# Transformer block with gated linear attention, pooling, cross-attention and a gated FFN

A Trainium2 kernel in Tile, and a series of changes to it. Each change is traced through the code, then its result is given.

The kernel runs one block over 256 tokens of width 2048. Every weight unit goes by sync DMA into "raw" tiles, and ScalarE and VectorE split it into a rounded part ("wh") and a remainder ("wl"). TensorE then accumulates three products per block in a PSUM tile of tag "mm" (of tag "aux" for the third va head), while norms, scores and other small products use tag "aux". `W.get` splits two units ahead of the one in use, activations share the 4 KiB "u" slots of pool big, and `main` with its `after` table interleaves the attention and pooling steps with the projection tiles. Tracked reads and writes on tiles order the engines, slots pass on after a tile's last access, and `behind` and `in_order` only add issue order on one engine.

## The inputs

The reference program's inputs, by name, type and shape:

~~~text
x: float32 [1, 256, 2048]
mem: float32 [1, 256, 2048]
g_mix: float32 [1, 2048]
w_in: float32 [1, 2048, 8208]
w_a2: float32 [1, 16, 512]
b_a: float32 [1, 512]
g_gla: float32 [1, 1024]
w_pool: float32 [1, 4, 256, 256]
pool_scale: float32 [1, 1024]
w_branch: float32 [1, 2048, 2048]
w_out: float32 [1, 2048, 2048]
g_cross: float32 [1, 2048]
g_mem: float32 [1, 2048]
w_cq: float32 [1, 2048, 2048]
w_ckv: float32 [1, 2048, 4096]
w_co: float32 [1, 2048, 2048]
g_ffn: float32 [1, 2048]
w_up: float32 [1, 2048, 11264]
conv_w: float32 [1, 3, 11264]
conv_b: float32 [1, 11264]
w_down: float32 [1, 5632, 2048]
g_final: float32 [2048]
~~~

## The kernel

This version passes the check below.

~~~python
from contextlib import ExitStack
import concourse.bass as bass
import concourse.tile as tile
from concourse import mybir
from concourse._compat import with_exitstack
F32 = mybir.dt.float32
F32R = mybir.dt.float32r
U32 = mybir.dt.uint32
AF = mybir.ActivationFunctionType
ALU = mybir.AluOpType
AX = mybir.AxisListType
P = 128
T = 256
D = 2048
NC = D // P
M = 256
EPS = 1e-6
HEADS = 4
FF_TILES = 44
THIRDS = ((0, 16), (16, 32), (32, 44))
ORDER = []
for _j in range(FF_TILES):
    ORDER.append(("up", _j))
    for _n, (_a, _b) in enumerate(THIRDS):
        if _j == min(_b, FF_TILES - 1):
            ORDER.append(("down", _n))
V_MIX, V_CROSS, V_MEM, V_FFN, V_FINAL = 0, 16, 32, 48, 64
V_BA, V_GLA, V_POOL = 80, 84, 92
V_CB, V_CW = 100, 188
V_ALL = V_CW + 264
WINDOWS = (2, 4, 8, 16)
LEVELS = (1, 2, 4, 8, 16, 32, 64)
N_MASK = 1 + len(LEVELS)
LOOK = 3
class Weights:
    def __init__(self, nc, raw, parts):
        self.nc, self.raw, self.parts = nc, raw, parts
        self.todo, self.made, self.loaded, self.at = [], {}, {}, 0
    def plan(self, aps):
        first = len(self.todo)
        self.todo += aps
        return first
    def load_pieces(self, i, n):
        ap = self.todo[i]
        half, step = ap.shape[1] // 2, ap.shape[1] // n
        raws = [self.raw.tile([P, half], F32, tag="raw", name=f"raw{i}_{h}", padded_shape=[P, 1040]) for h in range(2)]
        self.loaded[i] = raws
        def load(j):
            at = j * step
            self.nc.sync.dma_start(raws[at // half][:, at % half : at % half + step], ap[:, at : at + step])
        return [lambda j=j: load(j) for j in range(n)]
    def load(self, i):
        if i < len(self.todo) and i not in self.loaded:
            for piece in self.load_pieces(i, 2):
                piece()
    def pieces(self, i, n):
        self.load(i)
        raws = self.loaded.pop(i)
        half = raws[0].shape[1]
        step = 2 * half // n
        out = []
        for h in range(2):
            hi = self.parts.tile([P, half], F32R, tag="wh", name=f"wh{i}_{h}", padded_shape=[P, 1040])
            lo = self.parts.tile([P, half], F32R, tag="wl", name=f"wl{i}_{h}", padded_shape=[P, 1040])
            out.append((hi, lo))
        self.made[i] = out
        def make(j):
            h, at = j * step // half, j * step % half
            s = slice(at, at + step)
            src, hi, lo = raws[h][:, s], out[h][0][:, s], out[h][1][:, s]
            return self.nc.scalar.copy(hi, src), self.nc.vector.tensor_sub(lo, src, hi.bitcast(F32))
        return [lambda j=j: make(j) for j in range(n)]
    def split(self, i):
        if i >= len(self.todo) or i in self.made:
            return
        for make in self.pieces(i, 2):
            make()
    def get(self, i):
        for j in range(i, i + LOOK):
            self.split(j)
        return self.made.pop(i)
class Act:
    def __init__(self, pool, n, name):
        self.tiles = [pool.tile([P, 2, 512], F32R, tag="u", name=f"{name}{i}") for i in range((n + 1) // 2)]
    def both(self, c):
        return self.tiles[c // 2][:, c % 2, :]
    def hi(self, c):
        return self.tiles[c // 2][:, c % 2, 0:T]
    def lo(self, c):
        return self.tiles[c // 2][:, c % 2, T : 2 * T]
@with_exitstack
def block(ctx, tc, xT, memT, vecs, masks, wa2, wpool, w_va, w_in, w_branch, w_out, w_ckv_k, w_ckv_v, w_cq, w_co, w_up, w_down, out):
    nc = tc.nc
    PS = bass.MemoryType.PSUM
    const = ctx.enter_context(tc.tile_pool(name="const", bufs=1))
    raw = ctx.enter_context(tc.tile_pool(name="raw", bufs=6))
    parts = ctx.enter_context(tc.tile_pool(name="parts", bufs=5))
    big = ctx.enter_context(tc.tile_pool(name="big", bufs=29))
    sm = ctx.enter_context(tc.tile_pool(name="sm", bufs=2))
    mm = ctx.enter_context(tc.tile_pool(name="mm", bufs=4, space=PS))
    aux = ctx.enter_context(tc.tile_pool(name="aux", bufs=4, space=PS))
    W = Weights(nc, raw, parts)
    def flat(ap):
        return ap.rearrange("p k m -> p (k m)")
    va0 = W.plan([flat(w_va[h][:, 8 * j : 8 * j + 8, :]) for h in range(HEADS) for j in range(2)])
    in0 = W.plan([flat(w_in[m]) for m in range(56)])
    br0 = W.plan([flat(w_branch[m]) for m in range(NC)])
    out0 = W.plan([flat(w_out[m]) for m in range(NC)])
    ck0 = W.plan([flat(w_ckv_k[m]) for m in range(NC)])
    cv0 = W.plan([flat(w_ckv_v[g][:, 4 * j : 4 * j + 4, :]) for g in range(4) for j in range(4)])
    cq0 = W.plan([flat(w_cq[m]) for m in range(NC)])
    co0 = W.plan([flat(w_co[m]) for m in range(NC)])
    up0, down0 = {}, {}
    for kind, i in ORDER:
        if kind == "up":
            up0[i] = W.plan([flat(w_up[i + g * FF_TILES]) for g in range(2)])
        else:
            a, b = THIRDS[i]
            down0[i] = W.plan([flat(w_down[m][:, a:b, :]) for m in range(NC)])
    x = [big.tile([P, 4, T], F32, tag="u", name=f"x{i}") for i in range(4)]
    def xc(c):
        return x[c // 4][:, c % 4, :]
    vec = const.tile([P, V_ALL], F32, name="vec")
    nc.sync.dma_start(vec[:, 0:V_CB], vecs[:, 0:V_CB])
    def load_x(i):
        nc.sync.dma_start(x[i // 2][:, 2 * (i % 2) : 2 * (i % 2) + 2, :], xT[:, 2 * i : 2 * i + 2, :])
    for i, piece in enumerate(W.load_pieces(va0, 4) + W.load_pieces(va0 + 1, 4)):
        load_x(i)
        piece()
    nc.sync.dma_start(vec[:, V_CB:], vecs[:, V_CB:])
    eps_t = const.tile([P, 1], F32, name="eps_t")
    nc.vector.memset(eps_t, EPS)
    ones = const.tile([P, P], F32, name="ones")
    ident = const.tile([P, P], F32, name="ident")
    nc.vector.memset(ones, 1.0)
    scrap = const.tile([P, 1], F32, name="scrap")
    nc.scalar.activation(scrap, eps_t, AF.Square)
    def col(base, c):
        return vec[:, base + c : base + c + 1]
    pe = {}
    def behind(f, *args):
        with tc.issue_after(pe["last"].ins):
            return f(*args)
    def in_order(made, f):
        with ExitStack() as stack:
            for ins in made or ():
                stack.enter_context(tc.issue_after(ins.ins))
            return f()
    def split_gain(src, act, c, base):
        return (
            nc.scalar.activation(act.hi(c), src, AF.Identity, scale=col(base, c)),
            nc.vector.scalar_tensor_tensor(act.lo(c), src, col(base, c), act.hi(c).bitcast(F32), ALU.mult, ALU.subtract),
        )
    def split_plain(src, act, c):
        nc.scalar.copy(act.hi(c), src)
        nc.vector.tensor_sub(act.lo(c), src, act.hi(c).bitcast(F32))
    class Sum:
        def __init__(self, name, eng=None):
            self.acc = sm.tile([P, T], F32, tag="acc", name=f"acc_{name}", bufs=2)
            self.n, self.name, self.eng = 0, name, eng or nc.vector
        def square(self, src):
            sq = sm.tile([P, T], F32, tag="sq", name=f"sq_{self.name}_{self.n}", bufs=3)
            return sq, nc.scalar.activation(sq, src, AF.Square)
        def add(self, src):
            self.n += 1
            if self.n == 1:
                nc.scalar.activation(self.acc, src, AF.Square)
                return
            sq, a = self.square(src)
            return a, self.eng.tensor_add(self.acc, self.acc, sq)
        def cols(self, extra=None):
            ps = aux.tile([P, 2], F32, tag="aux", name=f"cps_{self.name}")
            for t in range(2):
                s = slice(t * P, (t + 1) * P)
                nc.tensor.matmul(ps[:, t : t + 1], lhsT=self.acc[:, s], rhs=ones[:, 0:1], start=True, stop=extra is None)
                if extra is not None:
                    nc.tensor.matmul(ps[:, t : t + 1], lhsT=extra[:, s], rhs=ones[:, 0:1], start=False, stop=True)
            v, y, z, r = (const.tile([P, 2], F32, name=f"rc{i}_{self.name}") for i in range(4))
            nc.vector.tensor_scalar(v, ps, 1.0 / D, EPS, ALU.mult, ALU.add)
            nc.scalar.activation(y, v, AF.Sqrt)
            nc.vector.reciprocal(y, y)
            nc.vector.tensor_mul(z, y, y)
            nc.vector.scalar_tensor_tensor(z, z, -0.5, v, ALU.mult, ALU.mult)
            nc.vector.scalar_tensor_tensor(r, z, 1.5, y, ALU.add, ALU.mult)
            return r
        def rows(self, rc, keep=True):
            ps = aux.tile([P, T], F32, tag="aux", name=f"rps_{self.name}")
            diag = sm.tile([P, T], F32, tag="sq", name=f"diag_{self.name}", bufs=3)
            for t in range(2):
                s = slice(t * P, (t + 1) * P)
                nc.vector.tensor_scalar(diag[:, s], ident, rc[:, t : t + 1], None, ALU.mult)
            nc.tensor.matmul(ps, lhsT=ones, rhs=diag, start=True, stop=True)
            if not keep:
                return ps
            r = const.tile([P, T], F32, tag="rB", name=f"rB_{self.name}", bufs=2)
            nc.vector.tensor_copy(r, ps)
            return r
    def rsqrt(r, s, scale, n, name):
        t1 = big.tile([P, 2, n], F32, tag="u", name=f"t1_{name}")
        t2 = big.tile([P, n], F32, tag="u", name=f"t2_{name}")
        v, y, z = t1[:, 0, :], t1[:, 1, :], t2
        nc.scalar.activation(y, s, AF.Ln, bias=eps_t, scale=scale)
        nc.vector.tensor_scalar(v, s, scale, EPS, ALU.mult, ALU.add)
        nc.scalar.activation(y, y, AF.Exp, scale=-0.5)
        nc.vector.tensor_mul(z, y, y)
        nc.vector.scalar_tensor_tensor(z, z, -0.5, v, ALU.mult, ALU.mult)
        nc.vector.scalar_tensor_tensor(r, z, 1.5, y, ALU.add, ALU.mult)
    def gemm(unit, act, name, n=NC):
        ps = mm.tile([P, 2 * T], F32, tag="mm", name=f"ps_{name}")
        products(ps, terms(W.get(unit), act, n))
        return ps
    def terms(wps, act, n):
        return [(wps[2 * k // n], k % (n // 2), act, k) for k in range(n)]
    def products(ps, terms, first=True, last=True):
        for i, ((hi, lo), k, act, c) in enumerate(terms):
            f = first and i == 0
            l = last and i == len(terms) - 1
            wh, wl = hi[:, k * P : (k + 1) * P], lo[:, k * P : (k + 1) * P]
            if f:
                nc.tensor.matmul(ps, lhsT=wh, rhs=act.both(c), start=True, stop=l, skip_group_check=True)
            pe["last"] = nc.tensor.matmul(ps[:, 0:T], lhsT=wl, rhs=act.hi(c), start=False, stop=l, skip_group_check=True)
            if not f:
                pe["last"] = nc.tensor.matmul(ps, lhsT=wh, rhs=act.both(c), start=False, stop=l, skip_group_check=True)
    def start_pair(units, act, name, n=NC, between=()):
        wps = [W.get(u) for u in units]
        pss = [mm.tile([P, 2 * T], F32, tag="mm", name=f"ps_{name}{i}") for i in range(2)]
        for half in range(2):
            for i in range(2):
                products(pss[i], terms(wps[i], act, n)[half * n // 2 : (half + 1) * n // 2], first=half == 0, last=half == 1)
                for f in between[2 * half + i : 2 * half + i + 1]:
                    behind(f)
        return pss
    def total(ps, name):
        t = sm.tile([P, T], F32, tag="ev", name=f"ev_{name}", bufs=3)
        nc.scalar.copy(t, ps[:, T : 2 * T])
        u = sm.tile([P, T], F32, tag="eu", name=f"eu_{name}", bufs=3)
        nc.vector.tensor_add(u, ps[:, 0:T], t)
        return u
    h = Act(big, NC, "h")
    ones_ps = aux.tile([P, P], F32, tag="aux", name="warm")
    for i in range(8):
        nc.tensor.matmul(ones_ps, lhsT=ones, rhs=ones, start=True, stop=True)
    s_mix, s_mix2 = Sum("mix"), Sum("mix2", nc.gpsimd)
    first = W.pieces(va0, 4) + W.pieces(va0 + 1, 4)
    made = None
    for i in range(8):
        for c in (2 * i, 2 * i + 1):
            made = in_order(made, lambda: split_gain(xc(c), h, c, V_MIX))
        made = in_order(made, first[i])
    todo = iter(range(NC))
    for i in (2, 3):
        for piece in W.pieces(va0 + i, 2):
            made = in_order(made, piece)
            for n in range((i - 1) * 2):
                in_order(made, lambda: (s_mix, s_mix2)[n % 2].add(xc(next(todo))))
    for c in todo:
        in_order(made, lambda: (s_mix, s_mix2)[c % 2].add(xc(c)))
    def const_loads():
        nc.sync.dma_start(mask, masks[:, 0 : N_MASK * P].rearrange("p (n i) -> p n i", i=P))
        nc.vector.tensor_copy(ident, mask[:, 0, :])
        nc.sync.dma_start(wa, wa2)
        for t in range(16):
            nc.gpsimd.memset(inv_f[:, t : t + 1], 1.0 / (t + 1))
    mask = big.tile([P, N_MASK, P], U32, tag="u", name="mask")
    wa = big.tile([16, 512], F32, tag="u", name="wa")
    inv_f = const.tile([P, 16], F32, name="inv_f")
    v = [big.tile([P, HEADS, T], F32, tag="u", name=f"v{t}") for t in range(2)]
    a_sb = const.tile([P, 2, 16], F32, name="a_sb")
    va_ps = {}
    def va_unit(hd, j):
        if j == 0:
            va_ps[hd] = [(aux.tile if hd == 2 else mm.tile)([P, 260], F32, tag="aux" if hd == 2 else "mm", name=f"va{hd}_{t}") for t in range(2)]
        wps = W.get(va0 + 2 * hd + j)
        for k in range(8):
            hi, lo = wps[k // 4]
            wh, wl = hi[:, (k % 4) * 260 : (k % 4 + 1) * 260], lo[:, (k % 4) * 260 : (k % 4 + 1) * 260]
            c = 8 * j + k
            for t in range(2):
                ps = va_ps[hd][t]
                xh, xl = h.hi(c)[:, t * P : (t + 1) * P], h.lo(c)[:, t * P : (t + 1) * P]
                nc.tensor.matmul(ps, lhsT=xh, rhs=wh, start=c == 0, stop=False)
                nc.tensor.matmul(ps, lhsT=xh, rhs=wl, start=False, stop=False)
                pe["last"] = nc.tensor.matmul(ps, lhsT=xl, rhs=wh, start=False, stop=c == NC - 1)
    def va_out(hd):
        for t in range(2):
            ps, r = va_ps[hd][t], rc[:, t : t + 1]
            nc.scalar.activation(v[t][:, hd, :], ps[:, 0:T], AF.Identity, scale=r)
            nc.vector.tensor_scalar(a_sb[:, t, 4 * hd : 4 * hd + 4], ps[:, T : T + 4], r, None, ALU.mult)
    for hd in range(HEADS):
        for j in range(2):
            va_unit(hd, j)
            if (hd, j) == (0, 1):
                const_loads()
            if (hd, j) == (1, 1):
                nc.vector.tensor_add(s_mix.acc, s_mix.acc, s_mix2.acc)
            if (hd, j) == (2, 0):
                rc = behind(s_mix.cols)
                for g in range(2):
                    va_out(g)
            if (hd, j) == (3, 0):
                rB = behind(s_mix.rows, rc)
        if hd > 1:
            va_out(hd)
    rr = [big.tile([P, 4, T], F32, tag="u", name=f"rr{i}") for i in range(2)]
    gates = [big.tile([P, 2, 2, T], F32, tag="u", name=f"g{i}") for i in range(8)]
    kq = [big.tile([P, HEADS, T], F32, tag="u", name=f"kq{i}") for i in range(2)]
    k_t, q_t = kq
    og, op = Act(big, 8, "og"), Act(big, 8, "op")
    gla = {}
    def tile_k(hd):
        u = total(gemm(in0 + hd, h, f"k{hd}"), f"k{hd}")
        nc.vector.tensor_mul(k_t[:, hd, :], u, rB)
    def tile_q(hd):
        u = total(gemm(in0 + 4 + hd, h, f"q{hd}"), f"q{hd}")
        nc.vector.scalar_tensor_tensor(q_t[:, hd, :], u, P ** -0.5, rB, ALU.mult, ALU.mult)
    def tile_r(c):
        u = total(gemm(in0 + 8 + c, h, f"r{c}"), f"r{c}")
        nc.vector.scalar_tensor_tensor(u, u, 0.5, rB, ALU.mult, ALU.mult)
        r_c = rr[c // 4][:, c % 4, :]
        nc.scalar.activation(r_c, u, AF.Tanh)
        nc.vector.scalar_tensor_tensor(r_c, r_c, 1.0, u, ALU.add, ALU.mult)
    def tile_p(g, n):
        if n == 0:
            gla["pt", g] = big.tile([P, 2, 16 + T], F32, tag="u", name=f"pt{g}")
            nc.gpsimd.memset(gla["pt", g][:, :, 0:16], 0.0)
        u = total(gemm(in0 + 40 + 2 * g + n, h, f"p{g}_{n}"), f"p{g}_{n}")
        nc.vector.tensor_mul(gla["pt", g][:, n, 16 : 16 + T], u, rB)
    def tile_gate(m, n):
        u = total(gemm(in0 + (16 if m < 12 else 24) + 2 * m + n, h, f"g{m}_{n}"), f"g{m}_{n}")
        nc.vector.tensor_mul(u, u, rB)
        nc.scalar.activation(gates[m // 2][:, m % 2, n, :], u, AF.Tanh, scale=0.5)
    def decay_1():
        aps = aux.tile([16, T], F32, tag="aux", name="aps")
        for t in range(2):
            nc.tensor.transpose(aps[:, t * P : (t + 1) * P], a_sb[:, t, :], ident)
        gla["aT"] = big.tile([16, T], F32, tag="u", name="aT")
        nc.vector.tensor_copy(gla["aT"], aps)
    def decay_2():
        gp = big.tile([P, HEADS, T], F32, tag="u", name="gp")
        for hd in range(HEADS):
            gps = aux.tile([P, T], F32, tag="aux", name=f"gps{hd}")
            nc.tensor.matmul(gps, lhsT=wa[:, hd * P : (hd + 1) * P], rhs=gla["aT"], start=True, stop=True)
            nc.vector.tensor_scalar(gp[:, hd, :], gps, col(V_BA, hd), None, ALU.add)
        la = big.tile([P, HEADS, T], F32, tag="u", name="la")
        nc.scalar.activation(la, gp, AF.Abs)
        nc.scalar.activation(la, la, AF.Exp, scale=-1.0)
        nc.scalar.activation(la, la, AF.Ln, bias=1.0)
        nc.vector.scalar_tensor_tensor(la, gp, 0.0, la, ALU.min, ALU.subtract)
        b = big.tile([P, HEADS, T], F32, tag="u", name="b")
        for hd in range(HEADS):
            for n in range(4):
                s = slice(64 * n, 64 * n + 64)
                nc.vector.tensor_tensor_scan(b[:, hd, s], la[:, hd, s], la[:, hd, s], 0.0, ALU.add, ALU.bypass)
        gla["b"] = b
        gla["at"] = big.tile([P, 2, HEADS, P], F32, tag="u", name="at")
        nc.gpsimd.memset(gla["at"], 0.0)
    def level_parts(n):
        s = LEVELS[n]
        b = gla["b"]
        e = big.tile([P, HEADS, T], F32, tag="u", name=f"e{s}")
        bv, ev, qv = (t.rearrange("p h t -> p (h t)").rearrange("p (n s) -> p n s", s=2 * s) for t in (b, e, q_t))
        nb = HEADS * T // (2 * s)
        border = bv[:, :, s - 1 : s]
        if s < 64:
            nc.vector.tensor_sub(ev, bv, border.to_broadcast([P, nb, 2 * s]))
            late = ev[:, :, s : 2 * s]
        else:
            nc.vector.tensor_sub(ev[:, :, 0:s], bv[:, :, 0:s], border.to_broadcast([P, nb, s]))
            late = bv[:, :, s : 2 * s]
        nc.scalar.activation(ev[:, :, 0:s], ev[:, :, 0:s], AF.Exp, scale=-1.0 / 16)
        nc.scalar.activation(ev[:, :, s : 2 * s], late, AF.Exp, scale=1.0 / 16)
        kl = big.tile([P, HEADS, T], F32, tag="u", name=f"kl{s}")
        nc.vector.tensor_mul(kl, k_t, e)
        nc.vector.tensor_mul(ev[:, :, s : 2 * s], ev[:, :, s : 2 * s], qv[:, :, s : 2 * s])
        gla[n] = (kl, ev)
    def level_scores(n):
        s = LEVELS[n]
        kl, ev = gla.pop(n)
        nb = P // (2 * s)
        ps = aux.tile([P, 2, HEADS, 64], F32, tag="aux", name=f"sc{s}")
        for t in range(2):
            for hd in range(HEADS):
                at = (2 * hd + t) * nb
                nc.tensor.matmul(ps[:, t, hd, :], lhsT=kl[:, hd, t * P : (t + 1) * P], rhs=ev[:, at : at + nb, s : 2 * s], start=True, stop=True)
        dst = gla["at"].rearrange("p t h i -> p (t h) i").rearrange("p g (n s) -> p g n s", s=2 * s)[:, :, :, s : 2 * s]
        m = mask[:, n + 1 : n + 2, :].rearrange("p g (n s) -> p g n s", s=2 * s)[:, :, :, s : 2 * s]
        src = ps.rearrange("p t h i -> p (t h) i").rearrange("p g (n s) -> p g n s", s=s)
        nc.vector.copy_predicated(dst, m.to_broadcast([P, 2 * HEADS, nb, s]), src)
    def diagonal():
        for t in range(2):
            ps = aux.tile([P, HEADS, P], F32, tag="aux", name=f"sc0_{t}")
            for hd in range(HEADS):
                s = slice(t * P, (t + 1) * P)
                nc.tensor.matmul(ps[:, hd, :], lhsT=k_t[:, hd, s], rhs=q_t[:, hd, s], start=True, stop=True)
            nc.vector.copy_predicated(gla["at"][:, t], mask[:, 0:1, :].to_broadcast([P, HEADS, P]), ps)
    def far_parts():
        b = gla["b"]
        e = big.tile([P, HEADS, T], F32, tag="u", name="e128")
        def last(n):
            return b[:, :, 64 * n + 63 : 64 * n + 64].to_broadcast([P, HEADS, 64])
        nc.vector.tensor_sub(e[:, :, 0:64], b[:, :, 0:64], last(0))
        nc.vector.tensor_sub(e[:, :, 0:64], e[:, :, 0:64], last(1))
        nc.vector.tensor_sub(e[:, :, 64:128], b[:, :, 64:128], last(1))
        nc.vector.tensor_add(e[:, :, 192:256], b[:, :, 192:256], last(2))
        nc.scalar.activation(e[:, :, 0:P], e[:, :, 0:P], AF.Exp, scale=-1.0 / 16)
        nc.scalar.activation(e[:, :, 128:192], b[:, :, 128:192], AF.Exp, scale=1.0 / 16)
        nc.scalar.activation(e[:, :, 192:256], e[:, :, 192:256], AF.Exp, scale=1.0 / 16)
        nc.vector.tensor_mul(e[:, :, 0:P], k_t[:, :, 0:P], e[:, :, 0:P])
        nc.vector.tensor_mul(e[:, :, P:T], q_t[:, :, P:T], e[:, :, P:T])
        gla["e"] = e
    def far_scores():
        e = gla["e"]
        ps = aux.tile([P, HEADS, P], F32, tag="aux", name="sc_far")
        for hd in range(HEADS):
            nc.tensor.matmul(ps[:, hd, :], lhsT=e[:, hd, 0:P], rhs=e[:, hd, P:T], start=True, stop=True)
        gla["far"] = big.tile([P, HEADS, P], F32, tag="u", name="far")
        nc.vector.tensor_copy(gla["far"], ps)
        gla["o"] = [big.tile([P, 4, T], F32, tag="u", name=f"o{i}") for i in range(2)]
        gla["so"] = big.tile([P, HEADS, T], F32, tag="u", name="so")
    def head_values(hd):
        at, far, o = gla["at"], gla["far"], gla["o"]
        for n in range(2):
            ps = aux.tile([P, T], F32, tag="aux", name=f"ops{hd}_{n}")
            vs = slice(n * P, (n + 1) * P)
            nc.tensor.matmul(ps[:, 0:P], lhsT=v[0][:, hd, vs], rhs=at[:, 0, hd, :], start=True, stop=True)
            nc.tensor.matmul(ps[:, P:T], lhsT=v[0][:, hd, vs], rhs=far[:, hd, :], start=True, stop=False)
            nc.tensor.matmul(ps[:, P:T], lhsT=v[1][:, hd, vs], rhs=at[:, 1, hd, :], start=False, stop=True)
            c = 2 * hd + n
            nc.vector.tensor_copy(o[c // 4][:, c % 4, :], ps)
            if n == 0:
                nc.scalar.activation(gla["so"][:, hd, :], ps, AF.Square)
            else:
                sq = sm.tile([P, T], F32, tag="sq", name=f"osq{hd}", bufs=3)
                nc.scalar.activation(sq, ps, AF.Square)
                nc.vector.tensor_add(gla["so"][:, hd, :], gla["so"][:, hd, :], sq)
    def head_norms():
        so = gla["so"].rearrange("p h t -> p (h t)")
        ro = big.tile([P, HEADS, T], F32, tag="u", name="ro")
        for i in range(2):
            ps = aux.tile([P, 2 * T], F32, tag="aux", name=f"oss{i}")
            nc.tensor.matmul(ps, lhsT=ones, rhs=so[:, 2 * i * T : 2 * (i + 1) * T], start=True, stop=True)
            rsqrt(ro.rearrange("p h t -> p (h t)")[:, 2 * i * T : 2 * (i + 1) * T], ps, 1.0 / T, 2 * T, f"o{i}")
        gla["ro"] = ro
    def gla_out(c):
        o_c, r_c = gla["o"][c // 4][:, c % 4, :], rr[c // 4][:, c % 4, :]
        nc.vector.scalar_tensor_tensor(o_c, o_c, col(V_GLA, c), gla["ro"][:, c // 2, :], ALU.mult, ALU.mult)
        nc.vector.tensor_mul(o_c, o_c, r_c)
        split_plain(o_c, og, c)
    def pool_load():
        gla["wp"] = [big.tile([P, 2, 2, T], F32, tag="u", name=f"wp{i}") for i in range(2)]
        for i in range(2):
            nc.sync.dma_start(gla["wp"][i], wpool[:, 2 * i : 2 * i + 2])
    def pool_sums(g):
        w, pt = WINDOWS[g], gla["pt", g]
        cur, s = pt, 1
        E = 16 + T
        while s < w:
            nxt = big.tile([P, 2, E], F32, tag="u", name=f"ws{g}_{s}")
            lo = 2 * s - 1
            nc.vector.tensor_add(nxt[:, :, lo:E], cur[:, :, lo:E], cur[:, :, lo - s : E - s])
            cur, s = nxt, 2 * s
        pl = big.tile([P, 2, T], F32, tag="u", name=f"pl{g}")
        nc.vector.scalar_tensor_tensor(pl, cur[:, :, 16:E], 1.0 / w, pt[:, :, 16:E], ALU.mult, ALU.subtract)
        head = pl[:, :, 0 : w - 1]
        nc.vector.tensor_mul(head, cur[:, :, 16 : 16 + w - 1], inv_f[:, None, 0 : w - 1].to_broadcast([P, 2, w - 1]))
        nc.vector.tensor_sub(head, head, pt[:, :, 16 : 16 + w - 1])
        gla["pl", g] = pl
    def pool_mix(g):
        wp, pl = gla["wp"], gla["pl", g]
        for n in range(2):
            ps = aux.tile([P, T], F32, tag="aux", name=f"pps{g}_{n}")
            for kk in range(2):
                nc.tensor.matmul(ps, lhsT=wp[g // 2][:, g % 2, kk, n * P : (n + 1) * P], rhs=pl[:, kk, :], start=kk == 0, stop=kk == 1)
            split_gain(ps, op, 2 * g + n, V_POOL)
    main = [lambda i=i: tile_k(i) for i in range(4)] + [lambda i=i: tile_q(i) for i in range(4)]
    main += [lambda i=i: tile_r(i) for i in range(8)]
    gate = [lambda m=m, n=n: tile_gate(m, n) for m in range(NC) for n in range(2)]
    main += gate[:24] + [lambda g=g, n=n: tile_p(g, n) for g in range(4) for n in range(2)] + gate[24:]
    after = {}
    def put(i, f):
        after.setdefault(i, []).append(f)
    put(0, decay_1)
    put(1, decay_2)
    put(8, diagonal)
    for n in range(len(LEVELS)):
        put(7 + 2 * n, lambda n=n: level_parts(n))
        put(10 + 2 * n, lambda n=n: level_scores(n))
    put(21, far_parts)
    put(24, far_scores)
    for hd in range(HEADS):
        put(25 + hd, lambda hd=hd: head_values(hd))
    put(30, head_norms)
    put(38, pool_load)
    for c in range(8):
        put(32 + c, lambda c=c: gla_out(c))
    for g in range(4):
        put(41 + 2 * g, lambda g=g: pool_sums(g))
        put(43 + 2 * g, lambda g=g: pool_mix(g))
    for i, f in enumerate(main):
        f()
        for g in after.get(i, []):
            behind(g)
    mg = Act(big, NC, "mg")
    for m in range(NC):
        wps = W.get(br0 + m)
        ys = []
        for n in (1, 0):
            ps = mm.tile([P, 2 * T], F32, tag="mm", name=f"br{m}_{n}")
            products(ps, [(wps[n], k, og if n == 0 else op, k) for k in range(8)])
            y = total(ps, f"br{m}_{n}")
            nc.vector.scalar_tensor_tensor(y, gates[m // 2][:, m % 2, n, :], 1.0, y, ALU.add, ALU.mult)
            ys.append(y)
        nc.vector.tensor_add(ys[0], ys[0], ys[1])
        nc.scalar.mul(mg.hi(m), ys[0], 0.5)
        nc.vector.scalar_tensor_tensor(mg.lo(m), ys[0], 0.5, mg.hi(m).bitcast(F32), ALU.mult, ALU.subtract)
    def residual(m, ps):
        nc.vector.tensor_add(xc(m), xc(m), ps[:, 0:T])
        nc.vector.tensor_add(xc(m), xc(m), ps[:, T : 2 * T])
    me, h2 = Act(big, NC, "me"), Act(big, NC, "h2")
    s_mem, s_c = Sum("mem", nc.gpsimd), Sum("wo")
    mt = [big.tile([P, 4, M], F32, tag="u", name=f"mt{i}") for i in range(4)]
    for m in range(NC):
        if m % 4 == 0:
            nc.sync.dma_start(mt[m // 4], memT[:, m : m + 4, :])
        residual(m, gemm(out0 + m, mg, f"wo{m}"))
        split_gain(xc(m), h2, m, V_CROSS)
        s_c.add(xc(m))
        split_gain(mt[m // 4][:, m % 4, :], me, m, V_MEM)
        s_mem.add(mt[m // 4][:, m % 4, :])
    kT = [big.tile([P, 4, M], F32, tag="u", name=f"kT{i}") for i in range(4)]
    def key_out(m, ps):
        u = total(ps, f"ck{m}")
        nc.vector.tensor_mul(kT[m // 4][:, m % 4, :], u, rM)
    pss = []
    for m in range(NC):
        ps = gemm(ck0 + m, me, f"ck{m}")
        pss.append(ps)
        if m == 0:
            rMc, rCc = behind(s_mem.cols), behind(s_c.cols)
        if m == 1:
            rM, rC = behind(s_mem.rows, rMc), behind(s_c.rows, rCc)
            for n in range(2):
                key_out(n, pss[n])
        elif m:
            key_out(m, ps)
    vm = [big.tile([P, 2, 512], F32, tag="u", name=f"vm{g}") for g in range(4)]
    for g in range(4):
        acc = [mm.tile([P, 512], F32, tag="mm", name=f"cv{g}_{t}") for t in range(2)]
        for j in range(4):
            wps = W.get(cv0 + 4 * g + j)
            for k in range(4):
                hi, lo = wps[k // 2]
                wh, wl = hi[:, (k % 2) * 512 : (k % 2 + 1) * 512], lo[:, (k % 2) * 512 : (k % 2 + 1) * 512]
                c = 4 * j + k
                for t in range(2):
                    xh, xl = me.hi(c)[:, t * P : (t + 1) * P], me.lo(c)[:, t * P : (t + 1) * P]
                    nc.tensor.matmul(acc[t], lhsT=xh, rhs=wh, start=c == 0, stop=False)
                    nc.tensor.matmul(acc[t], lhsT=xh, rhs=wl, start=False, stop=False)
                    nc.tensor.matmul(acc[t], lhsT=xl, rhs=wh, start=False, stop=c == NC - 1)
        for t in range(2):
            nc.scalar.activation(vm[g][:, t, :], acc[t], AF.Identity, scale=rMc[:, t : t + 1])
    SC = 512 ** -0.5
    oc = Act(big, NC, "oc")
    qa, ka, va, pa, pts = {}, {}, {}, {}, {}
    def query(hd, n):
        if n == 0:
            qa[hd], ka[hd] = Act(big, 4, f"qa{hd}"), Act(big, 4, f"ka{hd}")
        u = total(gemm(cq0 + 4 * hd + n, h2, f"cq{hd}_{n}"), f"cq{hd}_{n}")
        nc.vector.tensor_mul(u, u, rC)
        split_plain(u, qa[hd], n)
        split_plain(kT[hd][:, n, :], ka[hd], n)
    def attend(hd, t):
        if t == 0:
            pa[hd] = [aux.tile([P, T], F32, tag="aux", name=f"pTps{hd}_{j}") for j in range(2)]
        ts = slice(t * P, (t + 1) * P)
        ps = aux.tile([P, M], F32, tag="aux", name=f"cs{hd}_{t}")
        for n in range(4):
            qh, ql = qa[hd].hi(n)[:, ts], qa[hd].lo(n)[:, ts]
            nc.tensor.matmul(ps, lhsT=qh, rhs=ka[hd].hi(n), start=n == 0, stop=False)
            nc.tensor.matmul(ps, lhsT=qh, rhs=ka[hd].lo(n), start=False, stop=False)
            nc.tensor.matmul(ps, lhsT=ql, rhs=ka[hd].hi(n), start=False, stop=n == 3)
        mx = sm.tile([P, 1], F32, tag="mx", name=f"mx{hd}_{t}")
        nc.vector.tensor_reduce(mx, ps, AX.X, ALU.max)
        nc.vector.tensor_scalar(mx, mx, -SC, None, ALU.mult)
        pr = sm.tile([P, M], F32, tag="pr", name=f"pr{hd}_{t}")
        den = sm.tile([P, 1], F32, tag="den", name=f"den{hd}_{t}")
        nc.scalar.activation(pr, ps, AF.Exp, bias=mx, scale=SC, accum_out=den)
        nc.vector.reciprocal(den, den)
        nc.vector.tensor_scalar(pr, pr, den, None, ALU.mult)
        return pr
    def turn(hd, t, pr):
        for j in range(2):
            nc.tensor.transpose(pa[hd][j][:, t * P : (t + 1) * P], pr[:, j * P : (j + 1) * P], ident)
        if t == 1:
            pts[hd] = Act(big, 2, f"pT{hd}")
            for j in range(2):
                split_plain(pa[hd][j], pts[hd], j)
    def split_values(hd):
        vh, vl = (big.tile([P, 2, 512], F32R, tag="u", name=f"v{p}{hd}") for p in "hl")
        nc.scalar.copy(vh, vm[hd])
        nc.vector.tensor_sub(vl, vm[hd], vh.bitcast(F32))
        va[hd] = vh, vl
    def weigh(hd):
        vh, vl = va[hd]
        pT = pts[hd]
        for n in range(4):
            ps = aux.tile([P, T], F32, tag="aux", name=f"co{hd}_{n}")
            ns = slice(n * P, (n + 1) * P)
            for j in range(2):
                nc.tensor.matmul(ps, lhsT=vh[:, j, ns], rhs=pT.hi(j), start=j == 0, stop=False)
                nc.tensor.matmul(ps, lhsT=vh[:, j, ns], rhs=pT.lo(j), start=False, stop=False)
                nc.tensor.matmul(ps, lhsT=vl[:, j, ns], rhs=pT.hi(j), start=False, stop=j == 1)
            split_plain(ps, oc, 4 * hd + n)
    for i in range(16):
        query(i // 4, i % 4)
        hd = i // 4 - 1
        if hd >= 0 and i % 4 == 0:
            prs = [behind(attend, hd, t) for t in range(2)]
            split_values(hd)
        if hd >= 0 and i % 4 == 1:
            for t in range(2):
                behind(turn, hd, t, prs[t])
        if hd >= 0 and i % 4 == 2:
            behind(weigh, hd)
    h3, s_f = Act(big, NC, "h3"), Sum("wc")
    last = []
    def last_attend():
        last.extend(attend(3, t) for t in range(2))
        split_values(3)
    def last_weigh():
        for t in range(2):
            turn(3, t, last[t])
        weigh(3)
    def wc_evac(m, ps):
        residual(m, ps)
        split_gain(xc(m), h3, m, V_FFN)
        s_f.add(xc(m))
    for m, ps in enumerate(start_pair((co0, co0 + 1), oc, "wc", between=(last_attend, last_weigh))):
        wc_evac(m, ps)
    for m in range(2, NC):
        wc_evac(m, gemm(co0 + m, oc, f"wc{m}"))
    def conv(f, ps):
        e = total(ps, f"up{f}")
        ue = sm.tile([P, 2 + T], F32, tag="ue", name=f"ue{f}")
        nc.gpsimd.memset(ue[:, 0:2], 0.0)
        nc.vector.tensor_mul(ue[:, 2 : 2 + T], e, ffn["r"])
        y = sm.tile([P, T], F32, tag=f"cy{f // FF_TILES}", name=f"cy{f}")
        nc.scalar.activation(y, ue[:, 2 : 2 + T], AF.Identity, bias=col(V_CB, f), scale=col(V_CW, 176 + f))
        nc.vector.scalar_tensor_tensor(y, ue[:, 1 : 1 + T], col(V_CW, 88 + f), y, ALU.mult, ALU.add)
        nc.vector.scalar_tensor_tensor(y, ue[:, 0:T], col(V_CW, f), y, ALU.mult, ALU.add)
        return y
    ffn = {}
    ga = [Act(big, b - a, f"ga{n}_") for n, (a, b) in enumerate(THIRDS)]
    y_fin = [big.tile([P, 2, T], F32, tag="u", name=f"y{i}") for i in range(8)]
    def up_pair(j):
        n = [n for n, (a, b) in enumerate(THIRDS) if a <= j < b][0]
        pss = []
        for g in range(2):
            pss.append(gemm(up0[j] + g, h3, f"up{j}_{g}"))
            if j == 0:
                ffn["r"] = behind(s_f.cols) if g == 0 else behind(s_f.rows, ffn["r"])
        ys = [conv(j + g * FF_TILES, pss[g]) for g in range(2)]
        nc.scalar.activation(ys[0], ys[0], AF.Silu)
        nc.vector.tensor_mul(ys[0], ys[0], ys[1])
        split_plain(ys[0], ga[n], j - THIRDS[n][0])
    def down_first(n):
        a, b = THIRDS[n]
        for m in range(NC):
            residual(m, gemm(down0[n] + m, ga[n], f"dn{n}_{m}", b - a))
    for kind, i in ORDER[:-1]:
        if kind == "up":
            up_pair(i)
        else:
            down_first(i)
    def scale_last(m):
        nc.scalar.activation(y_fin[m // 2][:, m % 2, :], xc(m), AF.Identity, scale=col(V_FINAL, m))
    s_z = Sum("fin")
    n_last = THIRDS[-1][1] - THIRDS[-1][0]
    pss = start_pair((down0[2], down0[2] + 1), ga[2], "dl", n_last)
    for m in range(NC):
        residual(m, pss[m] if m < 2 else gemm(down0[2] + m, ga[2], f"dl{m}", n_last))
        if m < NC - 1:
            s_z.add(xc(m))
        else:
            sq, _ = s_z.square(xc(m))
        if m == 1:
            tc.keep_in_program_order(nc.scalar.activation(scrap, eps_t, AF.Sqrt))
        if m < NC - 1:
            scale_last(m)
    rc = s_z.cols(sq)
    scale_last(NC - 1)
    rZ = s_z.rows(rc, keep=False)
    for i in range(8):
        for n in range(2):
            nc.vector.tensor_mul(y_fin[i][:, n, :], y_fin[i][:, n, :], rZ)
        nc.sync.dma_start(out[:, 2 * i : 2 * i + 2, :], y_fin[i])
def kernel(x, mem, g_mix, w_in, w_a2, b_a, g_gla, w_pool, pool_scale, w_branch, w_out, g_cross, g_mem, w_cq, w_ckv, w_co, g_ffn, w_up, conv_w, conv_b, w_down, g_final):
    import numpy as np
    import concourse.bacc as bacc
    from concourse.bass_utils import run_bass_kernel_spmd
    def feat(a):
        return np.ascontiguousarray(a.T.reshape(-1, P, a.shape[0]).transpose(1, 0, 2))
    def tiles(w, n=P):
        k, m = w.shape
        return np.ascontiguousarray(w.reshape(k // P, P, m // n, n).transpose(2, 1, 0, 3))
    def cols(a):
        return a.reshape(-1, P).T
    w_in = w_in[0]
    q0, k0, v0, r0, a0, p0, g0 = 0, 512, 1024, 2048, 3072, 3088, 4112
    va = np.concatenate([np.concatenate([w_in[:, v0 + 256 * i : v0 + 256 * i + 256], w_in[:, a0 + 4 * i : a0 + 4 * i + 4]], axis=1) for i in range(4)], axis=1)
    kq = np.concatenate([w_in[:, k0 : k0 + 512], w_in[:, q0 : q0 + 512], w_in[:, r0 : r0 + 1024]], axis=1)
    gates = w_in[:, g0:].reshape(D, 2, NC, P).transpose(0, 2, 1, 3).reshape(D, 2 * D)
    vecs = np.concatenate([cols(a) for a in (g_mix[0], g_cross[0], g_mem[0], g_ffn[0], g_final, b_a[0], g_gla[0], pool_scale[0], conv_b[0], conv_w[0])], axis=1)
    j, i = np.arange(P)[:, None], np.arange(P)[None, :]
    masks = [j == i] + [(j // (2 * s) == i // (2 * s)) & ((j // s) % 2 == 0) & ((i // s) % 2 == 1) for s in LEVELS]
    masks = np.concatenate(masks, axis=1).astype(np.uint32)
    arrays = {
        "xT": feat(x[0]),
        "memT": feat(mem[0]),
        "vecs": np.ascontiguousarray(vecs),
        "masks": masks,
        "wa2": np.ascontiguousarray(w_a2[0]),
        "wpool": np.ascontiguousarray(w_pool[0].reshape(4, 2, P, 256).transpose(2, 0, 1, 3)),
        "w_va": tiles(va, 260),
        "w_in": tiles(np.concatenate([kq, gates[:, :3072], w_in[:, p0 : p0 + 1024], gates[:, 3072:]], axis=1)),
        "w_branch": tiles(w_branch[0]),
        "w_out": tiles(w_out[0]),
        "w_ckv_k": tiles(w_ckv[0][:, :D]),
        "w_ckv_v": tiles(w_ckv[0][:, D:], 512),
        "w_cq": tiles(w_cq[0]),
        "w_co": tiles(w_co[0]),
        "w_up": tiles(w_up[0]),
        "w_down": tiles(w_down[0]),
    }
    nc = bacc.Bacc("TRN2", target_bir_lowering=False, num_devices=1)
    args = [nc.dram_tensor(k, a.shape, mybir.dt.from_np(a.dtype), kind="ExternalInput").ap() for k, a in arrays.items()]
    o = nc.dram_tensor("out", (P, NC, T), F32, kind="ExternalOutput").ap()
    with tile.TileContext(nc) as tc:
        block(tc, *args, o)
    r = run_bass_kernel_spmd(nc, [arrays], core_ids=[0])
    return np.ascontiguousarray(r.results[0]["out"].transpose(2, 1, 0).reshape(1, T, D))
~~~

## The check

Each version is built for the chip and then run in the instruction-level simulator with its race detector on. The run must end, and the outputs must be finite and agree with the reference within bounds. A version can fail by a data race (a PSUM bank conflict among them), a semaphore race, a deadlock, NaN or inf, wrong values, a read of memory that it has not written, or a refusal by the build. The simulator fills memory that was never written with NaN and refuses most reads of bytes that still belong to an earlier tile. Tile gives a tile its slot at its first write; tiles of one tag take their slots in the order in which the code first writes them, while other ready work may be reordered; a deadlock over slots is found when the kernel is built.

## Change 1, to the kernel above

~~~diff
--- before.py
+++ after.py
@@ -42,32 +42,28 @@
         return first
     def load_pieces(self, i, n):
         ap = self.todo[i]
-        half, step = ap.shape[1] // 2, ap.shape[1] // n
-        raws = [self.raw.tile([P, half], F32, tag="raw", name=f"raw{i}_{h}", padded_shape=[P, 1040]) for h in range(2)]
-        self.loaded[i] = raws
-        def load(j):
-            at = j * step
-            self.nc.sync.dma_start(raws[at // half][:, at % half : at % half + step], ap[:, at : at + step])
-        return [lambda j=j: load(j) for j in range(n)]
+        t = self.raw.tile([P, ap.shape[1]], F32, tag="raw", name=f"raw{i}", padded_shape=[P, 2080])
+        self.loaded[i] = t
+        step = ap.shape[1] // n
+        return [lambda s=slice(j * step, (j + 1) * step): self.nc.sync.dma_start(t[:, s], ap[:, s]) for j in range(n)]
     def load(self, i):
         if i < len(self.todo) and i not in self.loaded:
-            for piece in self.load_pieces(i, 2):
-                piece()
+            self.load_pieces(i, 1)[0]()
     def pieces(self, i, n):
         self.load(i)
-        raws = self.loaded.pop(i)
-        half = raws[0].shape[1]
-        step = 2 * half // n
+        t = self.loaded.pop(i)
+        half = t.shape[1] // 2
         out = []
         for h in range(2):
             hi = self.parts.tile([P, half], F32R, tag="wh", name=f"wh{i}_{h}", padded_shape=[P, 1040])
             lo = self.parts.tile([P, half], F32R, tag="wl", name=f"wl{i}_{h}", padded_shape=[P, 1040])
             out.append((hi, lo))
         self.made[i] = out
+        step = t.shape[1] // n
         def make(j):
-            h, at = j * step // half, j * step % half
-            s = slice(at, at + step)
-            src, hi, lo = raws[h][:, s], out[h][0][:, s], out[h][1][:, s]
+            hi, lo = out[j * step // half]
+            at = j * step % half
+            src, hi, lo = t[:, j * step : (j + 1) * step], hi[:, at : at + step], lo[:, at : at + step]
             return self.nc.scalar.copy(hi, src), self.nc.vector.tensor_sub(lo, src, hi.bitcast(F32))
         return [lambda j=j: make(j) for j in range(n)]
     def split(self, i):
@@ -93,9 +89,9 @@
     nc = tc.nc
     PS = bass.MemoryType.PSUM
     const = ctx.enter_context(tc.tile_pool(name="const", bufs=1))
-    raw = ctx.enter_context(tc.tile_pool(name="raw", bufs=6))
+    raw = ctx.enter_context(tc.tile_pool(name="raw", bufs=3))
     parts = ctx.enter_context(tc.tile_pool(name="parts", bufs=5))
-    big = ctx.enter_context(tc.tile_pool(name="big", bufs=29))
+    big = ctx.enter_context(tc.tile_pool(name="big", bufs=30))
     sm = ctx.enter_context(tc.tile_pool(name="sm", bufs=2))
     mm = ctx.enter_context(tc.tile_pool(name="mm", bufs=4, space=PS))
     aux = ctx.enter_context(tc.tile_pool(name="aux", bufs=4, space=PS))
@@ -262,7 +258,7 @@
         for t in range(16):
             nc.gpsimd.memset(inv_f[:, t : t + 1], 1.0 / (t + 1))
     mask = big.tile([P, N_MASK, P], U32, tag="u", name="mask")
-    wa = big.tile([16, 512], F32, tag="u", name="wa")
+    wa = const.tile([16, 512], F32, name="wa")
     inv_f = const.tile([P, 16], F32, name="inv_f")
     v = [big.tile([P, HEADS, T], F32, tag="u", name=f"v{t}") for t in range(2)]
     a_sb = const.tile([P, 2, 16], F32, name="a_sb")
@@ -333,7 +329,7 @@
         aps = aux.tile([16, T], F32, tag="aux", name="aps")
         for t in range(2):
             nc.tensor.transpose(aps[:, t * P : (t + 1) * P], a_sb[:, t, :], ident)
-        gla["aT"] = big.tile([16, T], F32, tag="u", name="aT")
+        gla["aT"] = const.tile([16, T], F32, name="aT")
         nc.vector.tensor_copy(gla["aT"], aps)
     def decay_2():
         gp = big.tile([P, HEADS, T], F32, tag="u", name="gp")
~~~

The change merges each weight's two half-width "raw" tiles into one 2080-column tile with three buffers, raises big to 30 buffers, and moves wa and aT into const. Two things are to be checked: whether all the pools together fit the usable SBUF bytes of a partition, and whether make in pieces pairs every column slice of the merged tile with the matching slice of its hi and lo halves.

The pools are opened in the order const, raw, parts, big, sm. A "raw" tile is 2080 fp32 columns, 8,320 bytes, and three take 24,960. parts holds five "wh" and five "wl" tiles of 4,160 bytes, 41,600 together. big holds 30 slots of 4,096 bytes, 122,880. const needs at least 8,312 bytes: vec 1,808, ones and ident 512 each, two "rB" 2,048, wa 2,048, aT 1,024 and small tiles. That makes 197,752 bytes.

The Trainium skill (SBUF — State Buffer) leaves about 208 KiB, 212,992 bytes, per partition, so at most 15,240 remain for sm. Its tags need two acc, three each of sq, ev and eu, two pr, two each of cy0 and cy1, and two ue: 19,472 bytes before mx and den. Pool sm cannot be placed.

In `make`, a 2080-column tile with n = 4 has step 520 and half 1040. Pieces 0 to 3 read from columns 0, 520, 1040 and 1560 and write halves 0, 0, 1, 1 at 0, 520, 0, 520. The slices match, but the build refuses the pools.

Verdict: the build refuses it.

Result: the version was refused by the build.

~~~text
ValueError: Not enough space for pool "sm" with 19.1875 kb per partition, max_allocated=0 in MemoryType.SB. There was 14.1875 kb per partition left
  Pool allocated at kernel.py:95
  line 735, in kernel: block(tc, *args, o)
~~~

## Change 2, to the kernel above

~~~diff
--- before.py
+++ after.py
@@ -42,32 +42,28 @@
         return first
     def load_pieces(self, i, n):
         ap = self.todo[i]
-        half, step = ap.shape[1] // 2, ap.shape[1] // n
-        raws = [self.raw.tile([P, half], F32, tag="raw", name=f"raw{i}_{h}", padded_shape=[P, 1040]) for h in range(2)]
-        self.loaded[i] = raws
-        def load(j):
-            at = j * step
-            self.nc.sync.dma_start(raws[at // half][:, at % half : at % half + step], ap[:, at : at + step])
-        return [lambda j=j: load(j) for j in range(n)]
+        t = self.raw.tile([P, ap.shape[1]], F32, tag="raw", name=f"raw{i}", padded_shape=[P, 2080])
+        self.loaded[i] = t
+        step = ap.shape[1] // n
+        return [lambda s=slice(j * step, (j + 1) * step): self.nc.sync.dma_start(t[:, s], ap[:, s]) for j in range(n)]
     def load(self, i):
         if i < len(self.todo) and i not in self.loaded:
-            for piece in self.load_pieces(i, 2):
-                piece()
+            self.load_pieces(i, 1)[0]()
     def pieces(self, i, n):
         self.load(i)
-        raws = self.loaded.pop(i)
-        half = raws[0].shape[1]
-        step = 2 * half // n
+        t = self.loaded.pop(i)
+        half = t.shape[1] // 2
         out = []
         for h in range(2):
             hi = self.parts.tile([P, half], F32R, tag="wh", name=f"wh{i}_{h}", padded_shape=[P, 1040])
             lo = self.parts.tile([P, half], F32R, tag="wl", name=f"wl{i}_{h}", padded_shape=[P, 1040])
             out.append((hi, lo))
         self.made[i] = out
+        step = t.shape[1] // n
         def make(j):
-            h, at = j * step // half, j * step % half
-            s = slice(at, at + step)
-            src, hi, lo = raws[h][:, s], out[h][0][:, s], out[h][1][:, s]
+            hi, lo = out[j * step // half]
+            at = j * step % half
+            src, hi, lo = t[:, j * step : (j + 1) * step], hi[:, at : at + step], lo[:, at : at + step]
             return self.nc.scalar.copy(hi, src), self.nc.vector.tensor_sub(lo, src, hi.bitcast(F32))
         return [lambda j=j: make(j) for j in range(n)]
     def split(self, i):
@@ -93,9 +89,9 @@
     nc = tc.nc
     PS = bass.MemoryType.PSUM
     const = ctx.enter_context(tc.tile_pool(name="const", bufs=1))
-    raw = ctx.enter_context(tc.tile_pool(name="raw", bufs=6))
+    raw = ctx.enter_context(tc.tile_pool(name="raw", bufs=2))
     parts = ctx.enter_context(tc.tile_pool(name="parts", bufs=5))
-    big = ctx.enter_context(tc.tile_pool(name="big", bufs=29))
+    big = ctx.enter_context(tc.tile_pool(name="big", bufs=30))
     sm = ctx.enter_context(tc.tile_pool(name="sm", bufs=2))
     mm = ctx.enter_context(tc.tile_pool(name="mm", bufs=4, space=PS))
     aux = ctx.enter_context(tc.tile_pool(name="aux", bufs=4, space=PS))
@@ -262,7 +258,7 @@
         for t in range(16):
             nc.gpsimd.memset(inv_f[:, t : t + 1], 1.0 / (t + 1))
     mask = big.tile([P, N_MASK, P], U32, tag="u", name="mask")
-    wa = big.tile([16, 512], F32, tag="u", name="wa")
+    wa = const.tile([16, 512], F32, name="wa")
     inv_f = const.tile([P, 16], F32, name="inv_f")
     v = [big.tile([P, HEADS, T], F32, tag="u", name=f"v{t}") for t in range(2)]
     a_sb = const.tile([P, 2, 16], F32, name="a_sb")
@@ -333,7 +329,7 @@
         aps = aux.tile([16, T], F32, tag="aux", name="aps")
         for t in range(2):
             nc.tensor.transpose(aps[:, t * P : (t + 1) * P], a_sb[:, t, :], ident)
-        gla["aT"] = big.tile([16, T], F32, tag="u", name="aT")
+        gla["aT"] = const.tile([16, T], F32, name="aT")
         nc.vector.tensor_copy(gla["aT"], aps)
     def decay_2():
         gp = big.tile([P, HEADS, T], F32, tag="u", name="gp")
~~~

The change merges each weight's two "raw" halves into one 2080-column tile with two buffers, raises big to 30 buffers, and moves wa and aT into const. Two things are to be checked: whether every raw load can get one of two slots without waiting on work that itself waits on that load, and whether the enlarged big and const pools fit in SBUF beside the others.

`W.get(i)` splits units i to i+2, and each unit's "raw" tile is read only by its own `make` calls. With two slots, the load of unit j waits for the makes of unit j-2. Those need "wh" and "wl" slots, five per tag, which come free from the second half of unit j-5 and the first half of unit j-4. The matmuls that free them read weights already split and never the load of unit j, so each wait points to a lower unit. In `start_pair` two units fill four slots, both made before the next unit's halves. At the start, va0 and va0+1 take the two raw slots, and va0+2 waits for a slot only until the makes of va0 have run.

Per partition, raw takes 16,640 bytes, parts 41,600 and big 122,880. const with wa and aT takes about 8,860, and sm about 19,650 with small tiles padded to 32 bytes. The sum is near 209,630, below the about 208 KiB usable that the Trainium skill (SBUF — State Buffer) gives. big also loses two tiles and gains a slot.

Verdict: it passes the check.

Result: the version passed the check.

## Change 3, on top of change 2

~~~diff
--- before.py
+++ after.py
@@ -265,7 +265,7 @@
     va_ps = {}
     def va_unit(hd, j):
         if j == 0:
-            va_ps[hd] = [(aux.tile if hd == 2 else mm.tile)([P, 260], F32, tag="aux" if hd == 2 else "mm", name=f"va{hd}_{t}") for t in range(2)]
+            va_ps[hd] = [mm.tile([P, 260], F32, tag="mm", name=f"va{hd}_{t}") for t in range(2)]
         wps = W.get(va0 + 2 * hd + j)
         for k in range(8):
             hi, lo = wps[k // 4]
@@ -287,15 +287,13 @@
             va_unit(hd, j)
             if (hd, j) == (0, 1):
                 const_loads()
+            if (hd, j) == (1, 0):
+                nc.vector.tensor_add(s_mix.acc, s_mix.acc, s_mix2.acc)
+                rc = behind(s_mix.cols)
             if (hd, j) == (1, 1):
-                nc.vector.tensor_add(s_mix.acc, s_mix.acc, s_mix2.acc)
-            if (hd, j) == (2, 0):
-                rc = behind(s_mix.cols)
-                for g in range(2):
-                    va_out(g)
-            if (hd, j) == (3, 0):
+                va_out(0)
                 rB = behind(s_mix.rows, rc)
-        if hd > 1:
+        if hd:
             va_out(hd)
     rr = [big.tile([P, 4, T], F32, tag="u", name=f"rr{i}") for i in range(2)]
     gates = [big.tile([P, 2, 2, T], F32, tag="u", name=f"g{i}") for i in range(8)]
@@ -460,9 +458,9 @@
         head = pl[:, :, 0 : w - 1]
         nc.vector.tensor_mul(head, cur[:, :, 16 : 16 + w - 1], inv_f[:, None, 0 : w - 1].to_broadcast([P, 2, w - 1]))
         nc.vector.tensor_sub(head, head, pt[:, :, 16 : 16 + w - 1])
-        gla["pl", g] = pl
+        gla["pl"] = pl
     def pool_mix(g):
-        wp, pl = gla["wp"], gla["pl", g]
+        wp, pl = gla["wp"], gla["pl"]
         for n in range(2):
             ps = aux.tile([P, T], F32, tag="aux", name=f"pps{g}_{n}")
             for kk in range(2):
@@ -471,7 +469,7 @@
     main = [lambda i=i: tile_k(i) for i in range(4)] + [lambda i=i: tile_q(i) for i in range(4)]
     main += [lambda i=i: tile_r(i) for i in range(8)]
     gate = [lambda m=m, n=n: tile_gate(m, n) for m in range(NC) for n in range(2)]
-    main += gate[:24] + [lambda g=g, n=n: tile_p(g, n) for g in range(4) for n in range(2)] + gate[24:]
+    main += gate[:16] + [lambda g=g, n=n: tile_p(g, n) for g in range(4) for n in range(2)] + gate[16:]
     after = {}
     def put(i, f):
         after.setdefault(i, []).append(f)
@@ -480,9 +478,9 @@
     put(8, diagonal)
     for n in range(len(LEVELS)):
         put(7 + 2 * n, lambda n=n: level_parts(n))
-        put(10 + 2 * n, lambda n=n: level_scores(n))
+        put(9 + 2 * n, lambda n=n: level_scores(n))
     put(21, far_parts)
-    put(24, far_scores)
+    put(23, far_scores)
     for hd in range(HEADS):
         put(25 + hd, lambda hd=hd: head_values(hd))
     put(30, head_norms)
~~~

The change keeps all va_ps in mm, runs s_mix.cols, va_out and s_mix.rows earlier, moves tile_p eight tiles forward, advances level_scores and far_scores, and stores pl under one key. Two things are to be checked: whether each pool_mix reads gla["pl"] before the next pool_sums replaces it, and whether the "u" tiles live at once, with all four pt tiles waiting, fit in 30 slots.

`after[43]` holds `pool_mix(0)` and then `pool_sums(1)`; 45 and 47 have the same order for the next groups, and `pool_mix(3)` stands at 49. `gla` is a Python dict read as the code is traced, so each `pool_mix(g)` takes group g's tile before the key is replaced. That tile keeps its slot until its matmuls have read it.

`tile_p` now fills indices 32 to 39. At 38, live are x 4, h 8, g0 to g3, one rr, one o, ro, four pt, four og and two wp: 29. `gla_out(7)` frees rr, o and ro, leaving 26. g4 makes 27, and `pool_sums(0)` adds ws0_1 and pl: 29. At 47, six gates, three op, pt3, wp1, x, h and og make 27, and two ws tiles make 29. Thirty slots hold this.

Weight units leave plan order. During in0+40 to in0+47, the halves of in0+32 and in0+33 keep four "wh" and four "wl" slots, and during in0+34 to in0+39 those of in0+48 and in0+49 do. The fifth serves one half at a time, since the matmuls of a half need only that half. `W.get` of in0+38 and in0+39 splits in0+40 and in0+41 a second time; no matmul reads those tiles, so their slots return after the split. In the va stretch, `va_out(0)` and `va_out(1)` come before the first writes of the va2 and va3 tiles and free their "mm" slots.

Verdict: it passes the check.

Result: the version passed the check.

## Change 4, on top of change 2

~~~diff
--- before.py
+++ after.py
@@ -597,8 +597,10 @@
         nc.vector.tensor_sub(vl, vm[hd], vh.bitcast(F32))
         va[hd] = vh, vl
     def weigh(hd):
+        pT = Act(big, 2, f"pT{hd}")
+        for j in range(2):
+            split_plain(pa[hd][j], pT, j)
         vh, vl = va[hd]
-        pT = pts[hd]
         for n in range(4):
             ps = aux.tile([P, T], F32, tag="aux", name=f"co{hd}_{n}")
             ns = slice(n * P, (n + 1) * P)
@@ -611,13 +613,13 @@
         query(i // 4, i % 4)
         hd = i // 4 - 1
         if hd >= 0 and i % 4 == 0:
-            prs = [behind(attend, hd, t) for t in range(2)]
+            prs = [attend(hd, t) for t in range(2)]
             split_values(hd)
         if hd >= 0 and i % 4 == 1:
             for t in range(2):
-                behind(turn, hd, t, prs[t])
+                turn(hd, t, prs[t])
         if hd >= 0 and i % 4 == 2:
-            behind(weigh, hd)
+            weigh(hd)
     h3, s_f = Act(big, NC, "h3"), Sum("wc")
     last = []
     def last_attend():
@@ -650,12 +652,12 @@
     y_fin = [big.tile([P, 2, T], F32, tag="u", name=f"y{i}") for i in range(8)]
     def up_pair(j):
         n = [n for n, (a, b) in enumerate(THIRDS) if a <= j < b][0]
-        pss = []
+        ys = []
         for g in range(2):
-            pss.append(gemm(up0[j] + g, h3, f"up{j}_{g}"))
-            if j == 0:
-                ffn["r"] = behind(s_f.cols) if g == 0 else behind(s_f.rows, ffn["r"])
-        ys = [conv(j + g * FF_TILES, pss[g]) for g in range(2)]
+            ps = gemm(up0[j] + g, h3, f"up{j}_{g}")
+            if j == 0 and g == 0:
+                ffn["r"] = s_f.rows(s_f.cols())
+            ys.append(conv(j + g * FF_TILES, ps))
         nc.scalar.activation(ys[0], ys[0], AF.Silu)
         nc.vector.tensor_mul(ys[0], ys[0], ys[1])
         split_plain(ys[0], ga[n], j - THIRDS[n][0])
~~~

The change makes weigh split pa[hd] into its own pT, removes behind around attention steps and the first FFN norm, and calls conv directly after each gemm in up_pair. Two things are to be checked: whether pa[hd] can hold its "aux" slots until weigh reads it while other tiles still get theirs, and whether ffn["r"] holds the finished rows result before the first conv uses it.

In "aux" the first writes of one head come in the order two cs tiles, two pa tiles, four co tiles. `attend` ends its use of a cs tile with the Exp that makes `pr`, and `turn` transposes that `pr` into pa. At most one `query`, which uses "mm", stands between `turn` and `weigh`. `weigh` runs `split_plain(pa[hd][j], pT, j)` before its first co tile, and this split needs no aux slot. The two pa tiles therefore hold two of four slots, the finished cs tiles leave two for co, and each co is released by its own `split_plain`. `turn` still fills `pts[hd]`, one "u" tile that nothing later reads, so its slot returns after its writes. About 27 of the 30 "u" slots are live in `weigh`.

In `up_pair`, `ffn["r"] = s_f.rows(s_f.cols())` stands between the first gemm and the first `conv`. `rows` ends with `nc.vector.tensor_copy(r, ps)`, and `conv` reads that tile in its `tensor_mul`, a tracked read after write. s_f received all sixteen `add` calls in `wc_evac`. The third use of the two "rB" slots follows rB_mix's last reader, the fourth rB_mem's.

Verdict: it passes the check.

Result: the version passed the check.

## Change 5, on top of change 3

~~~diff
--- before.py
+++ after.py
@@ -265,7 +265,7 @@
     va_ps = {}
     def va_unit(hd, j):
         if j == 0:
-            va_ps[hd] = [mm.tile([P, 260], F32, tag="mm", name=f"va{hd}_{t}") for t in range(2)]
+            va_ps[hd] = [(aux.tile if hd == 2 else mm.tile)([P, 260], F32, tag="aux" if hd == 2 else "mm", name=f"va{hd}_{t}") for t in range(2)]
         wps = W.get(va0 + 2 * hd + j)
         for k in range(8):
             hi, lo = wps[k // 4]
@@ -287,13 +287,15 @@
             va_unit(hd, j)
             if (hd, j) == (0, 1):
                 const_loads()
-            if (hd, j) == (1, 0):
+            if (hd, j) == (1, 1):
                 nc.vector.tensor_add(s_mix.acc, s_mix.acc, s_mix2.acc)
+            if (hd, j) == (2, 0):
                 rc = behind(s_mix.cols)
-            if (hd, j) == (1, 1):
-                va_out(0)
+                for g in range(2):
+                    va_out(g)
+            if (hd, j) == (3, 0):
                 rB = behind(s_mix.rows, rc)
-        if hd:
+        if hd > 1:
             va_out(hd)
     rr = [big.tile([P, 4, T], F32, tag="u", name=f"rr{i}") for i in range(2)]
     gates = [big.tile([P, 2, 2, T], F32, tag="u", name=f"g{i}") for i in range(8)]
~~~

The change puts the third head's va_ps back in aux and moves the s_mix addition, s_mix.cols, va_out for the first two heads, and s_mix.rows later. Two things are to be checked: whether the four aux slots serve both va_ps[2] tiles together with the cols and rows tiles, and whether va_out(0) frees its mm slots before va_ps[3] needs them.

The first writes of tag "aux" in this stretch are the warm tile, the two va2 tiles, cps_mix and rps_mix. The first four fill the four slots. warm has no reader and is released after its eight matmuls, so rps_mix can take that slot. In addition, `va_out(2)` stands before the `rows` call at (3, 0), and cps_mix ends with the `tensor_scalar` in `cols`. The slots serve all five tiles.

Tag "mm" has four slots, and the va0 and va1 tiles fill them. After `va_unit(2, 0)`, which writes only aux tiles, the code runs `rc = behind(s_mix.cols)` and then `va_out(0)` and `va_out(1)`. `rc` depends on the `tensor_add` placed at (1, 1) and on one aux slot, never on a new mm slot. `behind` places its matmuls after those of `va_unit(2, 0)`, which also wait for no mm slot. The Identity activation and the `tensor_scalar` in `va_out` are the last readers of va0 and va1. All four mm slots are thus released by code that precedes `va_unit(3, 0)`, whose two tiles need two of them.

Verdict: it passes the check.

Result: the version passed the check.

## Change 6, on top of change 3

~~~diff
--- before.py
+++ after.py
@@ -458,9 +458,9 @@
         head = pl[:, :, 0 : w - 1]
         nc.vector.tensor_mul(head, cur[:, :, 16 : 16 + w - 1], inv_f[:, None, 0 : w - 1].to_broadcast([P, 2, w - 1]))
         nc.vector.tensor_sub(head, head, pt[:, :, 16 : 16 + w - 1])
-        gla["pl"] = pl
+        gla["pl", g] = pl
     def pool_mix(g):
-        wp, pl = gla["wp"], gla["pl"]
+        wp, pl = gla["wp"], gla["pl", g]
         for n in range(2):
             ps = aux.tile([P, T], F32, tag="aux", name=f"pps{g}_{n}")
             for kk in range(2):
@@ -469,7 +469,7 @@
     main = [lambda i=i: tile_k(i) for i in range(4)] + [lambda i=i: tile_q(i) for i in range(4)]
     main += [lambda i=i: tile_r(i) for i in range(8)]
     gate = [lambda m=m, n=n: tile_gate(m, n) for m in range(NC) for n in range(2)]
-    main += gate[:16] + [lambda g=g, n=n: tile_p(g, n) for g in range(4) for n in range(2)] + gate[16:]
+    main += gate[:24] + [lambda g=g, n=n: tile_p(g, n) for g in range(4) for n in range(2)] + gate[24:]
     after = {}
     def put(i, f):
         after.setdefault(i, []).append(f)
@@ -478,9 +478,9 @@
     put(8, diagonal)
     for n in range(len(LEVELS)):
         put(7 + 2 * n, lambda n=n: level_parts(n))
-        put(9 + 2 * n, lambda n=n: level_scores(n))
+        put(10 + 2 * n, lambda n=n: level_scores(n))
     put(21, far_parts)
-    put(23, far_scores)
+    put(24, far_scores)
     for hd in range(HEADS):
         put(25 + hd, lambda hd=hd: head_values(hd))
     put(30, head_norms)
~~~

The change keys pl by g again, moves tile_p back behind 24 gate tiles, and runs level_scores and far_scores one step later. Two things are to be checked: whether the "u" tiles live at once, with six gates tiles held during pool_sums, fit in 30 slots, and whether each level_scores and far_scores finishes its writes to gla["at"] and gla["far"] before head_values reads them.

`tile_p` runs at indices 40 to 47 again, with g0 to g5 written before it. At 39, x 4, h 8, six gates, four og and two wp make 24. Each `pool_sums` ends by giving back its pt and ws tiles and keeping pl; each `pool_mix` adds one op and gives back pl, and `pool_mix(1)` also frees wp0. At 47 after `pool_mix(2)`, x, h, six gates, og, three op, pt3 and wp1 make 27. `pool_sums(3)` holds at most two more, two ws tiles or ws3_8 with pl: 29. In the earlier stretch two e and kl pairs overlap, and at 20 x, h, mask, v, kq, b, at, rr, two gates and those four tiles make 27. Thirty slots suffice.

`level_scores(n)` runs at 10 + 2n, so the last is at 22, and `far_scores` is at 24. `head_values(0)` comes at 25. The gpsimd `memset`, the `copy_predicated` calls and the `tensor_copy` into `gla["far"]` all precede it in the code. Its matmuls read those tiles, so the tracked dependence makes them wait for every such write.

Verdict: it passes the check.

Result: the version passed the check.
